# Rotary embedding: one resident SBUF buffer of six slots with in-place bf16 halves, paired-slab DRAM layout, and per-parity tables

A Trainium2 kernel in Tile, reviewed for correctness before it was run.

## The reference

~~~python
import numpy as np
def setup_inputs():
    batch, seq, dim = 16, 512, 1024
    num_heads = 16
    return {
        "x": np.random.randn(batch, seq, dim).astype(np.float32),
        "cos": np.random.randn(seq, dim // num_heads // 2).astype(np.float32),
        "sin": np.random.randn(seq, dim // num_heads // 2).astype(np.float32),
        "num_heads": num_heads,
    }
def reference(x: np.ndarray, cos: np.ndarray, sin: np.ndarray, num_heads: int) -> np.ndarray:
    batch, seq, dim = x.shape
    head_dim = dim // num_heads
    half_dim = head_dim // 2
    x = x.reshape(batch, seq, num_heads, head_dim)
    x1, x2 = x[..., :half_dim], x[..., half_dim:]
    cos = cos[None, :, None, :]
    sin = sin[None, :, None, :]
    rotated = np.concatenate([
        x1 * cos - x2 * sin,
        x1 * sin + x2 * cos
    ], axis=-1)
    return rotated.astype(np.float32)
import numpy as _np_drawn
_drawn = setup_inputs
def setup_inputs():
    _np_drawn.random.seed(119921227)
    return _drawn()
~~~

## The kernel before

This version passed the check below.

~~~python
import dataclasses
from contextlib import ExitStack
import concourse.bass as bass
import concourse.tile as tile
from concourse import bass_utils, masks, mybir
from concourse._compat import with_exitstack
@with_exitstack
def kernel_body(
    ctx: ExitStack,
    tc: tile.TileContext,
    x: bass.AP,
    cos: bass.AP,
    sin: bass.AP,
    num_heads: int,
    out: bass.AP,
):
    nc = tc.nc
    P = nc.NUM_PARTITIONS
    batch, seq, dim = x.shape
    nh = num_heads
    hd = dim // nh
    half = hd // 2
    bf16 = mybir.dt.bfloat16
    f32 = mybir.dt.float32
    nb = 2
    slots = 5
    nslabs = batch // nb
    rpp = nb * seq // P
    W = rpp * dim
    SP = seq // rpp
    TW = rpp * half
    out_flat = out.rearrange("b s h d -> b s (h d)")
    singles = ctx.enter_context(tc.tile_pool(name="singles", bufs=1))
    slabs = ctx.enter_context(tc.tile_pool(name="slabs", bufs=slots))
    xpool = ctx.enter_context(tc.tile_pool(name="xpool", bufs=2))
    psum = ctx.enter_context(tc.tile_pool(
        name="psum", bufs=1, space=bass.MemoryType.PSUM))
    def dram(t, s, a=0, n=W):
        return bass.AP(tensor=t.tensor, offset=t.offset + s * nb * seq * dim + a,
                       ap=[[W, P], [1, n]])
    def view(t, offset, *dims):
        return dataclasses.replace(t, offset=t.offset + offset,
                                   ap=[t.ap[0], *[list(d) for d in dims]])
    slab = {}
    def load(s):
        queue = nc.sync if s < nslabs - 2 else nc.gpsimd
        slab[s] = slabs.tile([P, W], f32, tag="slab", name="slab")
        queue.dma_start(out=slab[s], in_=dram(x, s))
    TR = 32
    TQ = seq // TR // rpp
    TC = seq * half // TR
    raw = singles.tile([P, TC], f32, tag="raw")
    nc.vector.memset(raw, 0.0)
    def load_tables(queue):
        for i, src in enumerate((cos, sin)):
            to = dataclasses.replace(
                raw, offset=raw.offset + i * raw.ap[0][0],
                ap=[[P // TR * raw.ap[0][0], TR], [1, TC]])
            queue.dma_start(out=to, in_=bass.AP(
                tensor=src.tensor, offset=src.offset, ap=[[TC, TR], [1, TC]]))
    load(0)
    load_tables(nc.scalar)
    for s in range(1, slots):
        load(s)
    pick = singles.tile([P, 3 * TQ * P], bf16, tag="pick")
    nc.gpsimd.memset(pick, 0.0)
    for g in range(3):
        for j in range(TQ):
            part = view(pick, (g * TQ + j) * P + j, (SP, P // SP), (TQ, TR))
            nc.gpsimd.affine_select(
                out=part, in_=part, compare_op=mybir.AluOpType.not_equal,
                fill=-1.0 if g == 2 else 1.0, base=-1 if g else 0,
                pattern=[[0, P // SP], [-(P // TR), TR]], channel_multiplier=1)
    raw_b = singles.tile([P, TC], bf16, tag="raw_b")
    nc.gpsimd.tensor_copy(out=raw_b, in_=raw)
    acc = psum.tile([P, 2 * rpp * hd], f32, tag="acc")
    for g, at in ((0, 0), (0, half), (1, rpp * hd), (2, rpp * hd + half)):
        for j in range(TQ):
            nc.tensor.matmul(
                view(acc, at, (hd, rpp), (1, half)),
                view(pick, (g * TQ + j) * P, (1, P)),
                view(raw_b, j * TW, (half, rpp), (1, half)),
                start=j == 0, stop=j == TQ - 1)
    tab = singles.tile([P, 2 * rpp * hd], bf16, tag="tab")
    nc.vector.tensor_copy(out=tab, in_=acc)
    xb = {}
    def cast(u):
        s, r, n = u
        if r == 0:
            xb[s] = xpool.tile([P, W], bf16, tag="xb", name="xb")
        nc.scalar.copy(out=view(xb[s], r * dim, (1, n * dim)),
                       in_=view(slab[s], r * dim, (1, n * dim)))
    passes = []
    for s in range(nslabs):
        n = rpp if 1 <= s < nslabs - 2 else rpp // 2
        passes += [(s, r, n) for r in range(0, rpp, n)]
    cast(passes[0])
    for i, (s, r, n) in enumerate(passes):
        if i + 1 < len(passes):
            cast(passes[i + 1])
        xs = view(slab[s], r * dim, (1, n * dim))
        xu = view(xb[s], r * dim, (1, n * dim))
        t2 = view(slab[s].bitcast(bf16), 2 * r * dim, (1, n * dim))
        for t, a in ((t2, rpp * hd), (xu, 0)):
            nc.vector.tensor_mul(
                out=t, in0=xu,
                in1=view(tab, a + r * hd, (hd, n), (0, nh), (1, hd)))
        nc.vector.tensor_add(
            out=xu, in0=xu, in1=view(t2, half, (hd, n * nh), (-half, 2), (1, half)))
        nc.scalar.copy(out=xs, in_=xu)
        if r + n == rpp:
            nc.scalar.dma_start(out=dram(out_flat, s), in_=slab[s])
            if s + slots < nslabs:
                load(s + slots)
_INS = ['x', 'cos', 'sin', 'num_heads']
_OUTS = [((16, 512, 16, 64), 'float32')]
_NUMBERS = {'num_heads': 16}
def kernel(**inputs):
    import numpy as _np
    import concourse.bacc as _bacc
    import concourse.tile as _tile
    from concourse import mybir as _mybir
    from concourse.bass_utils import run_bass_kernel_spmd as _run
    nc = _bacc.Bacc("TRN2", target_bir_lowering=False, num_devices=1)
    arrays, args = {}, []
    for name in _INS:
        if name in _NUMBERS:
            args.append(_NUMBERS[name])
            continue
        a = _np.ascontiguousarray(inputs[name])
        if a.dtype.kind in "iu":
            a = a.astype(_np.int64)
        arrays[f"in_{name}_dram"] = a
        args.append(nc.dram_tensor(f"in_{name}_dram", a.shape, _mybir.dt.from_np(a.dtype), kind="ExternalInput").ap())
    for i, (shape, dtype) in enumerate(_OUTS):
        dt = _mybir.dt.from_np(_np.dtype(dtype))
        args.append(nc.dram_tensor(f"out_{i}_dram", shape, dt, kind="ExternalOutput").ap())
    with _tile.TileContext(nc) as tc:
        kernel_body(tc, *args)
    r = _run(nc, [arrays], core_ids=[0])
    got = tuple(r.results[0][f"out_{i}_dram"] for i in range(len(_OUTS)))
    return got[0]
~~~

## The change

The change drops the separate bf16 pool and keeps all slab data in one SBUF tile, `room`, so that six slabs fit instead of five. Each slab is cast in place: the bf16 copy takes the lower half of its own bytes, and the rotated product and the sum take the upper half. The result is then widened back over the whole region. Slabs are paired in DRAM, so each partition owns 16 consecutive rows and some loads and stores can move two slabs at once. This gives a separate cos/sin table for even and odd slabs.

~~~diff
--- before.py
+++ after.py
@@ -22,31 +22,35 @@
     half = hd // 2
     bf16 = mybir.dt.bfloat16
     f32 = mybir.dt.float32
     nb = 2
-    slots = 5
+    slots = 6
     nslabs = batch // nb
+    G = 2
     rpp = nb * seq // P
     W = rpp * dim
     SP = seq // rpp
     TW = rpp * half
     out_flat = out.rearrange("b s h d -> b s (h d)")
     singles = ctx.enter_context(tc.tile_pool(name="singles", bufs=1))
-    slabs = ctx.enter_context(tc.tile_pool(name="slabs", bufs=slots))
-    xpool = ctx.enter_context(tc.tile_pool(name="xpool", bufs=2))
     psum = ctx.enter_context(tc.tile_pool(
         name="psum", bufs=1, space=bass.MemoryType.PSUM))
-    def dram(t, s, a=0, n=W):
-        return bass.AP(tensor=t.tensor, offset=t.offset + s * nb * seq * dim + a,
-                       ap=[[W, P], [1, n]])
+    def dram(t, s, k):
+        return bass.AP(tensor=t.tensor,
+                       offset=t.offset + s // G * (G * nb * seq * dim) + s % G * W,
+                       ap=[[G * W, P], [1, k * W]])
     def view(t, offset, *dims):
         return dataclasses.replace(t, offset=t.offset + offset,
                                    ap=[t.ap[0], *[list(d) for d in dims]])
-    slab = {}
+    room = singles.tile([P, slots * W], f32, tag="room")
+    halves = room.bitcast(bf16)
+    def slab(s, k):
+        return view(room, s % slots * W, (1, k * W))
+    loads = {0: 1, 1: 1, 2: 2, 4: 2, 6: 1, 7: 1}
+    stores = {0: 1, 1: 1, 2: 1, 3: 1, 4: 2, 6: 1, 7: 1}
     def load(s):
-        queue = nc.sync if s < nslabs - 2 else nc.gpsimd
-        slab[s] = slabs.tile([P, W], f32, tag="slab", name="slab")
-        queue.dma_start(out=slab[s], in_=dram(x, s))
+        k = loads[s]
+        nc.sync.dma_start(out=slab(s, k), in_=dram(x, s, k))
     TR = 32
     TQ = seq // TR // rpp
     TC = seq * half // TR
     raw = singles.tile([P, TC], f32, tag="raw")
@@ -59,60 +63,72 @@
             queue.dma_start(out=to, in_=bass.AP(
                 tensor=src.tensor, offset=src.offset, ap=[[TC, TR], [1, TC]]))
     load(0)
     load_tables(nc.scalar)
-    for s in range(1, slots):
-        load(s)
-    pick = singles.tile([P, 3 * TQ * P], bf16, tag="pick")
+    for s in loads:
+        if 0 < s < slots:
+            load(s)
+    GP = SP // G
+    GT = G // TQ
+    pick = singles.tile([P, 3 * GT * P], bf16, tag="pick")
     nc.gpsimd.memset(pick, 0.0)
+    def selection(g, h):
+        return pick[:, (g * GT + h // TQ) * P:(g * GT + h // TQ + 1) * P]
     for g in range(3):
-        for j in range(TQ):
-            part = view(pick, (g * TQ + j) * P + j, (SP, P // SP), (TQ, TR))
+        for h in range(0, G, TQ):
+            part = view(selection(g, h), 0, (GP, P // GP), (1, GP))
             nc.gpsimd.affine_select(
                 out=part, in_=part, compare_op=mybir.AluOpType.not_equal,
-                fill=-1.0 if g == 2 else 1.0, base=-1 if g else 0,
-                pattern=[[0, P // SP], [-(P // TR), TR]], channel_multiplier=1)
+                fill=-1.0 if g == 2 else 1.0,
+                base=-(1 if g else 0) - h // TQ * (P // TR),
+                pattern=[[0, P // GP], [-(G // TQ) * (P // TR), GP]],
+                channel_multiplier=1)
     raw_b = singles.tile([P, TC], bf16, tag="raw_b")
     nc.gpsimd.tensor_copy(out=raw_b, in_=raw)
-    acc = psum.tile([P, 2 * rpp * hd], f32, tag="acc")
-    for g, at in ((0, 0), (0, half), (1, rpp * hd), (2, rpp * hd + half)):
-        for j in range(TQ):
+    tab = {}
+    def table(h):
+        acc = psum.tile([P, 2 * rpp * hd], f32, tag=f"acc{h}")
+        for g, at in ((0, 0), (0, half), (2, rpp * hd), (1, rpp * hd + half)):
             nc.tensor.matmul(
-                view(acc, at, (hd, rpp), (1, half)),
-                view(pick, (g * TQ + j) * P, (1, P)),
-                view(raw_b, j * TW, (half, rpp), (1, half)),
-                start=j == 0, stop=j == TQ - 1)
-    tab = singles.tile([P, 2 * rpp * hd], bf16, tag="tab")
-    nc.vector.tensor_copy(out=tab, in_=acc)
-    xb = {}
+                view(acc, at, (hd, rpp), (1, half)), selection(g, h),
+                view(raw_b, h % TQ * TW, (half, rpp), (1, half)),
+                start=True, stop=True)
+        tab[h] = singles.tile([P, 2 * rpp * hd], bf16, tag=f"tab{h}", name="tab")
+        nc.vector.tensor_copy(out=tab[h], in_=acc)
+    def span(u):
+        s, r, n = u
+        at, m = s % slots * W + r * dim, n * dim
+        return (m, view(room, at, (1, m)), view(halves, 2 * at, (1, m)),
+                view(halves, 2 * at + m, (1, m)))
     def cast(u):
-        s, r, n = u
-        if r == 0:
-            xb[s] = xpool.tile([P, W], bf16, tag="xb", name="xb")
-        nc.scalar.copy(out=view(xb[s], r * dim, (1, n * dim)),
-                       in_=view(slab[s], r * dim, (1, n * dim)))
+        m, full, low, high = span(u)
+        nc.scalar.copy(out=low, in_=full)
     passes = []
     for s in range(nslabs):
         n = rpp if 1 <= s < nslabs - 2 else rpp // 2
         passes += [(s, r, n) for r in range(0, rpp, n)]
     cast(passes[0])
-    for i, (s, r, n) in enumerate(passes):
+    for i, u in enumerate(passes):
+        s, r, n = u
+        if s < G and r == 0:
+            table(s)
         if i + 1 < len(passes):
             cast(passes[i + 1])
-        xs = view(slab[s], r * dim, (1, n * dim))
-        xu = view(xb[s], r * dim, (1, n * dim))
-        t2 = view(slab[s].bitcast(bf16), 2 * r * dim, (1, n * dim))
-        for t, a in ((t2, rpp * hd), (xu, 0)):
+        m, full, low, high = span(u)
+        turned = view(low, half, (hd, n * nh), (-half, 2), (1, half))
+        for out_, in_, a in ((high, turned, rpp * hd), (low, low, 0)):
             nc.vector.tensor_mul(
-                out=t, in0=xu,
-                in1=view(tab, a + r * hd, (hd, n), (0, nh), (1, hd)))
-        nc.vector.tensor_add(
-            out=xu, in0=xu, in1=view(t2, half, (hd, n * nh), (-half, 2), (1, half)))
-        nc.scalar.copy(out=xs, in_=xu)
+                out=out_, in0=in_,
+                in1=view(tab[s % G], a + r * hd, (hd, n), (0, nh), (1, hd)))
+        nc.vector.tensor_add(out=high, in0=low, in1=high)
+        nc.scalar.copy(out=full, in_=high)
         if r + n == rpp:
-            nc.scalar.dma_start(out=dram(out_flat, s), in_=slab[s])
-            if s + slots < nslabs:
-                load(s + slots)
+            for t, k in stores.items():
+                if t + k - 1 == s:
+                    nc.scalar.dma_start(out=dram(out_flat, t, k), in_=slab(t, k))
+                    for v in range(t + slots, t + k + slots):
+                        if v in loads:
+                            load(v)
 _INS = ['x', 'cos', 'sin', 'num_heads']
 _OUTS = [((16, 512, 16, 64), 'float32')]
 _NUMBERS = {'num_heads': 16}
 def kernel(**inputs):
~~~

## The check

The check is the build for the chip, then a run in the instruction-level simulator with its race detector on. The run must end, and the outputs must be finite and agree with the reference within bounds. The ways it can end:

A. it passes
B. a data race: two accesses to the same memory (SBUF, PSUM or DRAM) that nothing orders, a PSUM bank conflict among them
C. a semaphore race: a wait that different increments can meet, or an increment or clear that is not ordered with a wait and can change what the wait sees
D. deadlock or hang: instructions wait on each other for ever, whether the build finds the cycle, the simulator stops, or the run times out
E. NaN or inf turns up in an output or on the way
F. wrong values: finite, but they differ from the reference by more than the check allows
G. a read of memory that was never written or still holds another tile's data, or an access out of bounds
H. the build refuses the kernel: no space, an operand or instruction that the hardware rules do not allow, or a check of the builder such as low-precision accumulation
I. the chip stops the program with an error

## The review, before the run

Numbers used: `rpp`=8, `W`=8192, `SP`=64, `TQ`=2, `G`=2, `GP`=32, `GT`=1, `TW`=256, `TC`=512, eight slabs.

**In-place casts on ScalarE (least trusted).** `nc.scalar.copy(out=low, in_=full)` reads fp32 element i at byte 4i and writes bf16 at byte 2i. That write lands in source element i//2, which an ascending pass has already read.
- `nc.scalar.copy(out=full, in_=high)` reads byte 2m+2i and writes bytes 4i to 4i+3. The clobbered bf16 elements are 2i−m and 2i−m+1, both at most i while i ≤ m−1, so nothing unread is lost.
- The Trainium skill, "VectorE: DVE Perf Modes", warns that partial overlap breaks when VectorE splits a single-source op over two ports. These two copies are pinned to ScalarE, so that case does not arise.
- The VectorE ops overlap only exactly (`low` on `low`, `high` on `high`) or not at all (`turned` into `high`).
- A builder rule against partial overlap is the remaining doubt.

**Ordering inside `room`.** All views come from one tile, and the chain is data dependent throughout.
- The load writes `full`, and the cast reads `full` and writes `low`.
- The first multiply reads `turned`, which is `low`, and writes `high`. The second rewrites `low`, and the add reads both and writes `high`.
- The widening copy reads `high`, and the store reads `full`.
- Each link is a read after write through overlapping bytes, so every earlier read of the region is finished when it is overwritten.
- `turned` has a −32 step but covers exactly 0..m−1 of `low`.

**Slot reuse.** Initial loads 0, 1, 2 (two slabs) and 4 (two slabs) fill slots 0 to 5. Store 0 is followed in code by `load(6)` into slot 0, and store 1 by `load(7)` into slot 1. Every other `v` in the range is absent from `loads`. The casts of slabs 6 and 7 are emitted later than these loads. No tile rotates through a shared tag, so no slot wait can form a cycle.

**DRAM addressing.** A pair spans 128·2·8192 = 2,097,152 elements, which equals `G * nb * seq * dim`. Slab 7 ends at 3·2,097,152 + 8192 + 127·16384 + 8192 = 8,388,608, the end of the tensor. Two-slab transfers start only at even slabs and take adjacent slots 2–3 and 4–5. Rows are then exactly 64 KiB. Stores 0 and 1 interleave in DRAM by rows of `W`, but their bytes are disjoint. The table loads already interleaved partitions of `raw` in the version that passed.

**Tables.** Partition p of slab s holds sequence rows 16·(p%32) + 8·(s%2) + r.
- `raw` holds cos rows 16q..16q+15 at partition 4q and sin at 4q+1.
- The select condition p − 4c − (g>0) = 0 puts ±1 at row 4c or 4c+1 for columns c, c+32, c+64 and c+96.
- `h % TQ * TW` picks the eight rows of the parity. This matches `tab[s % G]`.
- The second table is now [−sin, +sin] applied to [x2, x1]. It gives x1·cos − x2·sin and x2·cos + x1·sin.

**PSUM.** Each `acc{h}` is 4 KiB, two banks; two tags use four of eight. Two `start=True` matmuls share a bank at disjoint columns. The Trainium skill, "PSUM — Partial Sum Buffer", says such a start clears bits and not data, and nothing accumulates afterwards. The old code also started a second group in the bank.

**Space.** 192 KiB for `room`, 2 for `raw`, 0.75 for `pick`, 1 for `raw_b` and 4 for the tables give 199.75 KiB. The Trainium skill, "SBUF — State Buffer", leaves about 208 KiB. The old layout used 198.5.

**Operand shapes.** The first multiply has two operands of three free dimensions and a flat output. Mixed shapes with equal counts were already accepted for multiply and add.

**Initialisation and numerics.** `raw` and `pick` are zeroed before use, and every slot is loaded before its cast. Rounding steps match the old path: bf16 input, table, products and sum.

Chances: A 0.80, B 0.05, C 0.01, D 0.02, E 0.01, F 0.04, G 0.02, H 0.04, I 0.01.

Forecast: A.

## The result

The version passed the check. It also gave the right result on a Trainium2 chip.

## Which parts matter

Each of these was run through the same check:

- the change without its part at lines 34 to 40 (from `slabs = ctx.enter_context(tc.tile_pool(name="slabs", bufs=slots))`) of the kernel before: was refused by the build ("AssertionError: in_.size() = 1048576, out.size() = 2097152 in_.shape = (128, 8192), out.shape = (128, 16384) /   line 156, in kernel: kernel_body(tc, *args) /   line 70, in kernel_body: load(s)")

## Why

**In-place narrowing and widening.** `nc.scalar.copy(out=low, in_=full)` reads fp32 element i at byte 4i and writes its bf16 at byte 2i, behind the reading point. `nc.scalar.copy(out=full, in_=high)` reads bf16 element i at byte 2m+2i and writes bytes 4i to 4i+3. Where those bytes fall inside `high`, they hold its elements 2i−m and 2i−m+1, and both are at most i for i ≤ m−1.

An ascending stream therefore never overwrites an unread element. Leaving the sum in `low` and widening from there would break this, because element i would land on bf16 elements 2i and 2i+1 (not run). Moving the copies to VectorE would add the two-port hazard that the review cites (not run).

**Order of the three VectorE steps.** The tuple `((high, turned, rpp * hd), (low, low, 0))` forms the rotated product before the cosine product replaces `low`. The first multiply reads `low` through `turned`, and the second overwrites those bytes, so a write after read orders them. With the entries swapped, `turned` would read values already multiplied by the cosine (not run).

**Sign of the second table.** The old code multiplied first and exchanged the halves in the add, so its table was +sin, then −sin. The new code exchanges first, through `view(low, half, (hd, n * nh), (-half, 2), (1, half))`. The table had to become −sin, then +sin, as `(2, rpp * hd), (1, rpp * hd + half)` does. Keeping the old order would flip the sine term in both halves (not run).

**Layout and tables together.** `s // G * (G * nb * seq * dim) + s % G * W` gives partition p of slab s the sequence rows 16·(p%32) + 8·(s%2) + r. The selection takes cos from row 4c of `raw` and sin from row 4c+1. `h % TQ * TW` then picks the first or second eight sequence rows. `tab[s % G]` uses the same parity, and using `tab[0]` throughout would be wrong for every odd slab (not run).

**Slot reuse without pool rotation.** Slots 0 and 1 are the only ones filled twice. Store 0 comes before `load(6)` in the code, and store 1 before `load(7)`, each pair on overlapping bytes of `room`. The later load must wait for the store to finish reading. The casts of slabs 6 and 7 come later in code than those loads, so they read the new data.

**PSUM.** Each matmul is a complete group with `start=True, stop=True`. Clearing the bank's written-bits with the second one costs nothing, since no later matmul adds to the first one's columns.

**The run with a part restored.** Putting back the pools and the old `dram(t, s, a=0, n=W)` was refused for a size mismatch, (128, 8192) against (128, 16384). The third argument, now k, was then taken as an element offset. The first two-slab entry in `loads` is slab 2, so in code order that call meets the assertion first. Loads 0 and 1 have matching sizes and pass it, each one element off. This shows only that the helper and its callers belong together.

**Not settled.** No run isolates the in-place copies, the table signs or the slot order. How the simulator evaluates an overlapping copy is not shown, nor are the margins of the numerical comparison.

## On a chip

A simulator pass alone leaves open whether ScalarE streams the overlapping `low`/`full` and `full`/`high` copies in ascending order on hardware. The byte layout shows only that the copies are safe if it does. The reported chip run gave the right result, which is consistent with that order for this kernel and these inputs only.

## The review in hindsight

The forecast was right. The deciding step was the byte count for the two overlapping copies: "The clobbered bf16 elements are 2i−m and 2i−m+1, both at most i while i ≤ m−1, so nothing unread is lost." The review joined this to the choice of engine, noting that the two copies are pinned to ScalarE and that VectorE sees only exact overlap or none. That covered the place it trusted least, given that ScalarE works upward through the elements, which the review assumed. Its remaining doubt, a builder rule against partial overlap, was settled by the build accepting the copies.

The table check was equally useful. It worked out both the row mapping and the sign order instead of assuming that the old table still fitted the new order of operations.

One statement is loose: "Each link is a read after write through overlapping bytes". The link from the first multiply to the second is a write after read on `low`, and slot reuse is a write after read from store to load. The conclusion holds, because these links are ordered too, but a reader should name them separately: the first is the one that swapping the multiplies would break (not run).

The operand-shape remark leaned on precedent. The old multiply had one operand with three free dimensions, while the new first multiply has two with different shapes. The run shows the combination is accepted.

## What to carry to other kernels

When a change converts dtypes inside one buffer, write out the byte read and the byte written for element i, and check which half holds the narrow data in each direction and which engine does the copy. VectorE may split a single-source op over two ports, so an ascending argument does not carry over to it. When a helper's positional arguments change meaning, check every caller, since the restored old helper was refused for a size mismatch only where the sizes differed.
